# A change to a kernel

A Trainium2 kernel in Tile. Each change is traced through the code before it is run; then its result is given, and at the end why.

## The inputs

From the reference program:

~~~python
D_MODEL = 2048
BATCH = 1
SEQ = 512
DEPTH = 1
DN_HEADS = D_MODEL // 256
DN_HEAD_DIM = 128
DN_DIM = DN_HEADS * DN_HEAD_DIM
CONV_WIDTH = 4
CHUNK = 64
DF_HEADS = D_MODEL // 512
DF_HEAD_DIM = 128
DF_DIM = DF_HEADS * 2 * DF_HEAD_DIM
Q_BLOCK = 128
NUM_BUCKETS = 32
MAX_DISTANCE = 128
D_FF = 4 * D_MODEL
IN_COLS = 4 * DN_DIM + 2 * DN_HEADS + 3 * DF_DIM
MIX_WIDTH = DN_DIM + DF_DIM
kernel_name = "hybrid_gdn_diffattn_block"
_drawn_inputs = setup_inputs
def setup_inputs(seed: int = 0) -> dict:
    key = jax.random.key(seed)
    ks = jax.random.split(key, 20)
    f32 = jnp.float32
    nrm = lambda k, shape, s: jax.random.normal(k, shape, f32) * s
    x = jax.random.normal(ks[0], (BATCH, SEQ, D_MODEL), f32)
    attn_norm = 1.0 + nrm(ks[1], (DEPTH, D_MODEL), 0.02)
    w_in = nrm(ks[2], (DEPTH, D_MODEL, IN_COLS), D_MODEL ** -0.5)
    conv_w = nrm(ks[3], (DEPTH, CONV_WIDTH, 3 * DN_DIM), CONV_WIDTH ** -0.5)
    a_log = jnp.log(jax.random.uniform(ks[4], (DEPTH, DN_HEADS), f32, 1.0, 16.0))
    dt = jnp.exp(jax.random.uniform(ks[5], (DEPTH, DN_HEADS), f32, math.log(1e-3), math.log(1e-1)))
    dt_bias = dt + jnp.log(-jnp.expm1(-dt))
    dn_norm = 1.0 + nrm(ks[6], (DEPTH, DN_HEAD_DIM), 0.02)
    lambda_q1 = nrm(ks[7], (DEPTH, DF_HEAD_DIM), 0.1)
    lambda_k1 = nrm(ks[8], (DEPTH, DF_HEAD_DIM), 0.1)
    lambda_q2 = nrm(ks[9], (DEPTH, DF_HEAD_DIM), 0.1)
    lambda_k2 = nrm(ks[10], (DEPTH, DF_HEAD_DIM), 0.1)
    df_norm = 1.0 + nrm(ks[11], (DEPTH, 2 * DF_HEAD_DIM), 0.02)
    rel_bias = nrm(ks[12], (NUM_BUCKETS, DF_HEADS), 0.2)
    w_o = nrm(ks[13], (DEPTH, MIX_WIDTH, D_MODEL), MIX_WIDTH ** -0.5)
    mlp_norm = 1.0 + nrm(ks[14], (DEPTH, D_MODEL), 0.02)
    w_up = nrm(ks[15], (DEPTH, D_MODEL, D_FF), D_MODEL ** -0.5)
    w_down = nrm(ks[16], (DEPTH, D_FF, D_MODEL), D_FF ** -0.5)
    final_norm = 1.0 + nrm(ks[17], (D_MODEL,), 0.02)
    return {"x": x, "attn_norm": attn_norm, "w_in": w_in, "conv_w": conv_w,
            "a_log": a_log, "dt_bias": dt_bias, "dn_norm": dn_norm,
            "lambda_q1": lambda_q1, "lambda_k1": lambda_k1,
            "lambda_q2": lambda_q2, "lambda_k2": lambda_k2, "df_norm": df_norm,
            "rel_bias": rel_bias, "w_o": w_o, "mlp_norm": mlp_norm,
            "w_up": w_up, "w_down": w_down, "final_norm": final_norm}
def setup_inputs(seed=0):
    import zlib
    import numpy as np
    out = dict(_drawn_inputs(seed))
    spreads = {}
    factors = {'dn_norm': 7.644,
     'lambda_k1': 3.53,
     'lambda_q2': 3.444,
     'df_norm': 5.601,
     'mlp_norm': 3.393,
     'final_norm': 2.819}
    for name, (base, spread) in spreads.items():
        noise = np.random.default_rng([zlib.crc32(name.encode()), seed]).standard_normal(out[name].shape)
        drawn = base * np.exp(spread * noise) if base else spread * noise
        out[name] = __import__('jax').numpy.asarray(drawn.astype(out[name].dtype))
    for name, factor in factors.items():
        out[name] = (out[name] * factor).astype(out[name].dtype)
    return out
~~~

## The kernel

This version passes the check below. Parts that the changes do not touch are left out, as marked.

~~~python
import math
from contextlib import ExitStack, nullcontext
import numpy as np
import concourse.bass as bass
import concourse.tile as tile
from concourse import mybir
from concourse._compat import with_exitstack
from concourse.masks import make_identity
F32 = mybir.dt.float32
F32R = mybir.dt.float32r
AF = mybir.ActivationFunctionType
ALU = mybir.AluOpType
AX = mybir.AxisListType.X
P = 128
S = 512
NT = S // P
D = 2048
KD = D // P
NH = 8
NF = 4
DFF = 8192
NB = 32
NEG = -1.0e30
@with_exitstack
def hybrid_block(ctx: ExitStack, tc: tile.TileContext, x, attn_norm, w_in, conv_w, a_log, dt_bias,
                 dn_norm, lq1, lk1, lq2, lk2, df_norm, rel_bias, w_o, mlp_norm, w_up, w_down,
                 final_norm, onehot, out):
    nc = tc.nc
    V, A, G, T = nc.vector, nc.scalar, nc.gpsimd, nc.tensor
    cp = ctx.enter_context(tc.tile_pool(name="cp", bufs=1))
    mp = ctx.enter_context(tc.tile_pool(name="mp", bufs=1))
    bp = ctx.enter_context(tc.tile_pool(name="bp", bufs=1))
    dp = ctx.enter_context(tc.tile_pool(name="dp", bufs=1, space=bass.MemoryType.DRAM))
    ps = ctx.enter_context(tc.tile_pool(name="ps", bufs=8, space=bass.MemoryType.PSUM))
    BUFS = {"g": 21, "u": 16, "raw": 7, "hi": 3, "lo": 3}
    uid = [0]
    def big(tag, shape, dt=F32, nm=None):
        uid[0] += 1
        return bp.tile(shape, dt, tag=tag, bufs=BUFS[tag], name=f"{nm or tag}_{uid[0]}")
    def small(n, nm="sm", dt=F32):
        uid[0] += 1
        return mp.tile([P, n], dt, tag=f"small{n}", bufs=8, name=f"{nm}_{uid[0]}")
    def bank():
        uid[0] += 1
        return ps.tile([P, 512], F32, tag="p", bufs=8, name=f"p_{uid[0]}")
    acc = sps = bank
    def flat(t):
        return t.rearrange("p c s -> p (c s)")
    def quad(t):
        return t.rearrange("p (c s) -> p c s", c=NT)
    xt = []
    for t in range(NT):
        row = []
        for i in range(2):
            z = big("g", [P, 2, 512], nm="x")
            (nc.sync if i else A).dma_start(out=flat(z), in_=x[0, t * P:(t + 1) * P, i * 1024:(i + 1) * 1024])
            row += [z[:, 0, :], z[:, 1, :]]
        xt.append(row)
    ident = cp.tile([P, P], F32, name="ident")
    make_identity(nc, ident)
    ones = cp.tile([P, P], F32, name="ones")
    G.memset(ones, 1.0)
    upper = cp.tile([P, P], F32, name="upper")
    G.affine_select(upper, ones, [[1, P]], ALU.is_ge, 0.0, base=0, channel_multiplier=-1)
    slow = cp.tile([P, P], F32, name="slow")
    G.affine_select(slow, ones, [[-1, P]], ALU.is_gt, 0.0, base=0, channel_multiplier=1)
    flip = cp.tile([P, P], F32, name="flip")
    G.affine_select(flip, ones, [[1, P]], ALU.is_equal, 0.0, base=-(P - 1), channel_multiplier=1)
    mhalf = cp.tile([P, 16], F32, name="mhalf")
    G.memset(mhalf, -0.5)
    vrow = cp.tile([39, P], F32, name="vrow")
# ... lines 72 to 74 left out
    crow = cp.tile([96, P], F32, name="crow")
# ... lines 76 to 78 left out
    vec = cp.tile([P, 39], F32, name="vec")
# ... lines 80 to 82 left out
    cw = cp.tile([P, 96], F32, name="cw")
    V.tensor_scalar(cw, pc[:, 0:96], 0.5, None, op0=ALU.mult)
    g_attn, g_mlp, g_dn = vec[:, 0:16], vec[:, 16:32], vec[:, 32:33]
    g_df = cp.tile([P, 2], F32, name="g_df")
    lam_init = 0.8 - 0.6 * math.exp(-0.3 * 0)
    V.tensor_scalar(g_df, vec[:, 33:35], 1.0 - lam_init, None, op0=ALU.mult)
    alb = cp.tile([P, 16], F32, name="alb")
    A.dma_start(out=alb[:, 0:8], in_=bass.AP(a_log.tensor, a_log.offset, [[0, P], [1, 8]]))
    A.dma_start(out=alb[:, 8:16], in_=bass.AP(dt_bias.tensor, dt_bias.offset, [[0, P], [1, 8]]))
    ea = cp.tile([P, 8], F32, name="ea")
    A.activation(ea, alb[:, 0:8], AF.Exp)
    lp = cp.tile([P, 2], F32, name="lp")
    V.tensor_mul(lp[:, 0:1], vec[:, 35:36], vec[:, 36:37])
    V.tensor_mul(lp[:, 1:2], vec[:, 37:38], vec[:, 38:39])
    plam = sps()
    T.matmul(plam[:, 0:2], lhsT=ones, rhs=lp, start=True, stop=True)
    le = cp.tile([P, 2], F32, name="le")
    A.activation(le, plam[:, 0:2], AF.Exp)
    lam = cp.tile([P, 1], F32, name="lam")
    V.scalar_tensor_tensor(lam, le[:, 0:1], lam_init, le[:, 1:2], op0=ALU.add, op1=ALU.subtract)
    rb = cp.tile([P, NF], F32, name="rb")
    G.memset(rb, 0.0)
    G.memset(rb[32:33, :], NEG)
    A.dma_start(out=rb[0:NB, :], in_=rel_bias)
    oh = big("g", [P, 383], nm="oh")
    A.dma_start(out=oh, in_=onehot)
    prb = sps()
    T.matmul(prb[:NF, :383], lhsT=rb, rhs=oh, start=True, stop=True)
    rrow = big("g", [NF, 383], nm="rrow")
    V.tensor_copy(rrow, prb[:NF, :383])
    rscr = dp.tile([NF, 383], F32, name="rscr")
    A.dma_start(out=rscr, in_=rrow)
    def rsqrt(dst, src, n, scale, eps):
        t = small(n, "rs")
        G.tensor_scalar(t, src, scale, eps, op0=ALU.mult, op1=ALU.add)
        G.tensor_tensor(dst, t, mhalf[:, 0:n], op=ALU.pow)
    def load_w(src, shape, chain=True):
        raw = big("raw", [P, int(np.prod(shape[1:]))])
        with tc.issue_after(last_load[0].ins) if last_load[0] else nullcontext():
            d = nc.sync.dma_start(out=raw.rearrange("p (k n) -> p k n", k=shape[1]), in_=src)
        if chain:
            last_load[0] = d
        return raw
    last_load = [None]
    def parts(raw, k, tags=("hi", "lo")):
        n = raw.shape[1]
        hi, lo = (big(t, [P, n], F32R) for t in tags)
        A.activation(hi, raw, AF.Copy)
        V.tensor_sub(lo, raw, hi.bitcast(F32))
        return tuple(z.rearrange("p (k n) -> p k n", k=k) for z in (hi, lo))
    def split(src, shape, tags=("hi", "lo")):
        return parts(load_w(src, shape), shape[1], tags)
    def split_rows(psrc, scale):
        u = big("u", [P, 2, 512], F32R)
        hi, lo = u[:, 0, :], u[:, 1, :]
        if scale is None:
            A.activation(hi, psrc, AF.Copy)
            V.tensor_sub(lo, psrc, hi.bitcast(F32))
        else:
            A.activation(hi, psrc, AF.Identity, scale=scale)
            V.scalar_tensor_tensor(lo, psrc, scale, hi.bitcast(F32), op0=ALU.mult, op1=ALU.subtract)
        return hi, lo
    def to_feature_major(rows, rstd, scales):
        r = []
        for q in range(4):
            rq = []
            for t in range(NT):
                if t % 2 == 0:
                    z = big("g", [P, 2, 512], nm="un")
                V.tensor_scalar(z[:, t % 2, :], rows[t][q], rstd[t], None, op0=ALU.mult)
                rq.append(z[:, t % 2, :])
            for k in range(4 * q, 4 * q + 4):
                pt = bank()
                for t in range(NT):
                    T.transpose(pt[:, t * P:(t + 1) * P], rq[t][:, (k % 4) * P:(k % 4 + 1) * P], ident)
                r.append(split_rows(pt, scales[:, k:k + 1]))
        return r
    def sumsq(src, col, on_act):
        junk = big("g", [P, 512], nm="junk")
        if on_act:
            A.activation(junk, src, AF.Square, accum_out=col)
        else:
            V.scalar_tensor_tensor(junk, src, 1.0, src, op0=ALU.mult, op1=ALU.mult, accum_out=col)
    def rms_col(ss, eps):
        tot = small(1, "tot")
        V.tensor_reduce(tot, ss, axis=AX, op=ALU.add)
        rs = small(1, "rstd")
        rsqrt(rs, tot, 1, 1.0 / D, eps)
        return rs
    def rms_rows(rows, eps, on_act=(True, True, True, True)):
        r = []
        for t in range(NT):
            ss = small(4, "ss")
            for q in range(4):
                sumsq(rows[t][q], ss[:, q:q + 1], on_act[q])
            r.append(rms_col(ss, eps))
        return r
    def cols_steps(po, w, col, act):
        for u in range(2):
            hi, lo = split(w[u * 1024:(u + 1) * 1024, col:col + P].rearrange("(k p) n -> p k n", p=P), [P, 8, P])
            for j in range(8):
                k = u * 8 + j
                ah, al = act[k]
                T.matmul(po, lhsT=hi[:, j, :], rhs=ah, start=k == 0, stop=False)
                T.matmul(po, lhsT=hi[:, j, :], rhs=al, start=False, stop=False)
                T.matmul(po, lhsT=lo[:, j, :], rhs=ah, start=False, stop=k == KD - 1)
            yield
    def gemm_cols(w, col, act):
        po = acc()
        for _ in cols_steps(po, w, col, act):
            pass
        return po
    def gemm_rows(w, row0, nk, col, n, act):
        po = [acc() for _ in range(NT)]
        per = max(j for j in range(1, 1024 // n + 1) if nk % j == 0)
        for u in range(nk // per):
            r0 = row0 + u * per * P
            hi, lo = split(w[r0:r0 + per * P, col:col + n].rearrange("(k p) n -> p k n", p=P), [P, per, n])
            for j in range(per):
                k = u * per + j
                ah, al = act[k]
                for t in range(NT):
                    o = po[t][:, 0:n]
                    st = slice(t * P, (t + 1) * P)
                    T.matmul(o, lhsT=ah[:, st], rhs=hi[:, j, :], start=k == 0, stop=False)
                    T.matmul(o, lhsT=ah[:, st], rhs=lo[:, j, :], start=False, stop=False)
                    T.matmul(o, lhsT=al[:, st], rhs=hi[:, j, :], start=False, stop=k == nk - 1)
        return po
    uT = to_feature_major(xt, rms_rows(xt, 1e-6, (True, False, True, False)), g_attn)
    W = w_in[0]
    C_Z, C_DQ, C_DK, C_DV = 3072, 4112, 5136, 6160
    sz = [big("g", [P, 2, NT, P], nm="sz") for _ in range(4)]
    ab = cp.tile([P, NT, 16], F32, name="ab")
    for lo_h, nh in ((0, 3), (3, 3), (6, 2)):
        n = nh * P + (16 if lo_h == 6 else 0)
        po = gemm_rows(W, 0, KD, C_Z + lo_h * P, n, uT)
        for t in range(NT):
            th = big("g", [P, nh * P], nm="th")
            A.activation(th, po[t][:, 0:nh * P], AF.Tanh, scale=0.5)
            for i in range(nh):
                hd = lo_h + i
                V.scalar_tensor_tensor(sz[hd // 2][:, hd % 2, t, :], th[:, i * P:(i + 1) * P], 1.0,
                                       po[t][:, i * P:(i + 1) * P], op0=ALU.add, op1=ALU.mult)
            if lo_h == 6:
                V.tensor_copy(ab[:, t, :], po[t][:, nh * P:nh * P + 16])
    NS = NH * NT
    beta = cp.tile([P, NH, NT], F32, name="beta")
    gg = cp.tile([P, NH, NT], F32, name="gg")
    bv = ab[:, :, 0:8].rearrange("p t h -> p h t")
    av = ab[:, :, 8:16].rearrange("p t h -> p h t")
    def s32(nm):
        uid[0] += 1
        return mp.tile([P, NH, NT], F32, tag="s32", bufs=6, name=f"{nm}_{uid[0]}")
# ... lines 236 to 251 left out
    for c in (13, 11, 9, 7, 5, 3, 1):
        V.tensor_mul(dd, dd, s2)
        V.tensor_scalar(dd, dd, 1.0 / c, None, op0=ALU.add)
    V.scalar_tensor_tensor(dd, ex, 2.0, dd, op0=ALU.mult, op1=ALU.mult)
    V.tensor_scalar(xa, xa, 0.0, None, op0=ALU.max)
    V.tensor_add(dd, dd, xa)
    V.scalar_tensor_tensor(gg, dd, -1.0, ea.unsqueeze(2).to_broadcast([P, NH, NT]), op0=ALU.mult, op1=ALU.mult)
    ggf = gg.rearrange("p h t -> p (h t)")
    dec = cp.tile([P, 3, NH, NT], F32, name="dec")
    for i, m in enumerate((upper, slow, ones)):
        pg = sps()
        T.matmul(pg[:, 0:NS], lhsT=m, rhs=ggf, start=True, stop=True)
        A.activation(dec[:, i].rearrange("p h t -> p (h t)"), pg[:, 0:NS], AF.Exp)
    def conv_silu(po, tile_i, dst):
        z = big("g", [P, 2, 512], nm="cv")
        c, th = z[:, 0, :], z[:, 1, :]
        A.activation(c, po, AF.Identity, scale=cw[:, 72 + tile_i:73 + tile_i])
        for sft in (1, 2, 3):
            j = 3 - sft
            V.scalar_tensor_tensor(c[:, sft:], po[:, 0:512 - sft], cw[:, 24 * j + tile_i:24 * j + tile_i + 1],
                                   c[:, sft:], op0=ALU.mult, op1=ALU.add)
        A.activation(th, c, AF.Tanh)
        V.scalar_tensor_tensor(dst, quad(th), 1.0, quad(c), op0=ALU.add, op1=ALU.mult)
    def bc(col, n=P):
        return col.unsqueeze(2).to_broadcast([P, NT, n])
    def b4(nm):
        return big("g", [P, 8, P], nm=nm)
    def delta_proj(b):
        heads = (2 * b, 2 * b + 1)
        h0 = heads[0]
        hs = slice(h0, h0 + 2)
        kq = []
        vT = b4("vT")
        for i, hd in enumerate(heads):
            t = b4("kq").rearrange("p (c a) s -> p c a s", a=2)
            conv_silu(gemm_cols(W, 1024 + hd * P, uT), 8 + hd, t[:, :, 0, :])
            conv_silu(gemm_cols(W, hd * P, uT), hd, t[:, :, 1, :])
            conv_silu(gemm_cols(W, 2048 + hd * P, uT), 16 + hd, vT[:, 4 * i:4 * i + 4, :])
            kq.append(t)
        idx = [(i, c, 4 * i + c) for i in range(2) for c in range(NT)]
        nrm = small(16, "nrm")
        dm, pT = b4("dm"), b4("pT")
# ... lines 294 to 329 left out
        G.affine_select(pT, pT, [[0, 8], [1, P]], ALU.is_ge, 0.0, base=0, channel_multiplier=-1)
        for i in range(2):
            for c2 in range(2):
                pq = sps()
                n = 4 * i + 2 * c2
                for e in range(2):
                    c = 2 * c2 + e
                    T.matmul(pq[:, e * 256:(e + 1) * 256], lhsT=kq[i][:, c, 0, :],
                             rhs=kq[i][:, c, :, :].rearrange("p a s -> p (a s)"), start=True, stop=True)
                    V.scalar_tensor_tensor(dm[:, n + e, :], pq[:, e * 256:e * 256 + P], bkn2[:, n + e:n + e + 1],
                                           dm[:, n + e, :], op0=ALU.mult, op1=ALU.mult)
                V.tensor_tensor(pT[:, n:n + 2, :], pq.rearrange("p (a b s) -> p a b s", a=2, b=2)[:, :, 1, :],
                                pT[:, n:n + 2, :], op=ALU.mult)
        mscr = dp.tile([8, 4, 32, 32], F32, name=f"mscr_{h0}")
        tscr = dp.tile([8, 4, 32, 32], F32, name=f"tscr_{h0}")
        for b in range(4):
            A.dma_start(out=mscr[:, b].rearrange("c r s -> r c s"), in_=dm[32 * b:32 * b + 32, :, 32 * b:32 * b + 32])
        L = big("raw", [P, 1024], nm="L")
        for r in range(4):
            A.dma_start(out=L[32 * r:32 * r + 32, :], in_=mscr.rearrange("c b r s -> (c b) (r s)"))
        V.memset(L[:, 0:1024:33], -1.0)
        Lv = L.rearrange("p (r s) -> p r s", r=32)
        work = big("raw", [P, 4, 256], nm="X")
        X = work[:, 0, :].rearrange("p (r s) -> p r s", r=8)
        G.memset(X, 0.0)
        for r in range(4):
            G.memset(X[32 * r:32 * r + 32].rearrange("p r s -> p (r s)")[:, 8 * r:8 * r + 232:33], 1.0)
        for c in range(30, -1, -1):
            n = 32 - c
            tmp = work[:, 1 + c % 2, 0:8 * n].rearrange("p (r s) -> p r s", r=8)
            V.tensor_tensor(tmp, X[:, :, c:32], Lv[:, c:32, c].unsqueeze(1).to_broadcast([P, 8, n]), op=ALU.mult)
            V.tensor_reduce(X[:, :, c:c + 1], tmp, axis=AX, op=ALU.add, negate=True)
        tw = tscr.rearrange("c b (q r) s -> q (c b) (r s)", q=4)
        for r in range(4):
            A.dma_start(out=tw[r], in_=X[32 * r:32 * r + 32].rearrange("p r s -> p (r s)"))
        return dict(heads=heads, kq=kq, vb=vT, dm=dm, pT=pT, tscr=tscr, nbe=nbe, qn=qn1)
    def delta_scan(heads, kq, vb, dm, pT, tscr, nbe, qn):
        t0 = b4("t0")
# ... lines 368 to 370 left out
        ut = b4("ut")
# ... lines 372 to 377 left out
        R = b4("R")
# ... lines 379 to 410 left out
        for i, hd in enumerate(heads):
# ... lines 412 to 417 left out
        for c in range(NT):
            w = b4("scan")
            for i, hd in enumerate(heads):
# ... lines 421 to 436 left out
                if c < NT - 1:
# ... lines 438 to 443 left out
                    state[i] = S1
                p4 = sps()
                T.matmul(p4[:, 0:P], lhsT=pT[:, n, :], rhs=y, start=True, stop=True)
                if c == 0:
                    A.activation(o[:, n, :], p4[:, 0:P], AF.Copy)
                else:
                    V.tensor_add(o[:, n, :], p4[:, 0:P], o[:, n, :])
                A.activation(junk, o[:, n, :], AF.Square, accum_out=oss[:, n:n + 1])
        q2, fac = small(8, "q2"), small(8, "fac")
        V.tensor_mul(q2, qn, qn)
        V.tensor_mul(q2, q2, oss)
        rsqrt(fac, q2, 8, 1.0 / P, 1e-6)
        V.scalar_tensor_tensor(fac, fac, 0.5, qn, op0=ALU.mult, op1=ALU.mult)
        yt = big("g", [P, 2, 512], nm="yt")
        for i, hd in enumerate(heads):
            for c in range(NT):
                n = 4 * i + c
                V.scalar_tensor_tensor(o[:, n, :], o[:, n, :], fac[:, n:n + 1], sz[hd // 2][:, i, c, :], op0=ALU.mult, op1=ALU.mult)
            py = sps()
            for c in range(NT):
                T.transpose(py[:, c * P:(c + 1) * P], o[:, 4 * i + c, :], ident)
            A.activation(yt[:, i, :], py, AF.Identity, scale=g_dn)
        nc.sync.dma_start(out=yscr[heads[0] // 2], in_=flat(yt))
    yscr = [dp.tile([P, 1024], F32, name=f"yscr_{i}") for i in range(KD // 2)]
    before = None
    for b in range(NH // 2):
        now = delta_proj(b)
        if before:
            delta_scan(**before)
        before = now
    delta_scan(**before)
    def attention(hd, vt, voff):
        qT, kT = big("g", [P, 2, 512], nm="dq"), big("g", [P, 2, 512], nm="dk")
        for m in range(2):
            A.activation(kT[:, m, :], gemm_cols(W, C_DK + (2 * hd + m) * P, uT), AF.Copy)
            A.activation(qT[:, m, :], gemm_cols(W, C_DQ + (2 * hd + m) * P, uT), AF.Copy, scale=P ** -0.5)
        on = big("g", [P, NT, 256], nm="on")
        for i in range(NT):
            nk = (i + 1) * P
            far = max(nk - 256, 0)
            bs = bias[:, hd, 256 - (nk - far):256]
            ee, sm = big("g", [P, 2, 512], nm="e"), []
            for m in range(2):
                pl = sps()
                T.matmul(pl[:, 0:nk], lhsT=qT[:, m, i * P:(i + 1) * P], rhs=kT[:, m, 0:nk], start=True, stop=True)
                e = ee[:, m, :]
                V.tensor_add(e[:, far:nk], pl[:, far:nk], bs)
                if far:
                    A.activation(e[:, 0:far], pl[:, 0:far], AF.Copy)
                nm = small(1, "nm")
                V.tensor_reduce(nm, e[:, 0:nk], axis=AX, op=ALU.max, negate=True)
                s = small(1, "s")
                A.activation(e[:, 0:nk], e[:, 0:nk], AF.Exp, bias=nm, accum_out=s)
                sm.append(s)
            rs = [small(1, "r0"), small(1, "r1")]
            V.reciprocal(rs[0], sm[0])
            V.reciprocal(rs[1], sm[1])
            nl = small(1, "nl")
            V.scalar_tensor_tensor(nl, rs[1], -1.0, sm[0], op0=ALU.mult, op1=ALU.mult)
            V.tensor_mul(nl, nl, lam)
            V.scalar_tensor_tensor(ee[:, 0, 0:nk], ee[:, 1, 0:nk], nl, ee[:, 0, 0:nk], op0=ALU.mult, op1=ALU.add)
            pt = sps()
            for kb in range(i + 1):
                T.transpose(pt[:, kb * P:(kb + 1) * P], ee[:, 0, kb * P:(kb + 1) * P], ident)
            z = big("g", [P, 2, 512], nm="at")
            at, junk = z[:, 0, :], z[:, 1, 0:256]
            A.activation(at[:, 0:nk], pt[:, 0:nk], AF.Copy)
            po = sps()
            for kb in range(i + 1):
                T.matmul(po[:, 0:256], lhsT=at[:, kb * P:(kb + 1) * P], rhs=vt[kb][:, voff:voff + 256],
                         start=kb == 0, stop=kb == i)
            ot = on[:, i, :]
            A.activation(ot, po[:, 0:256], AF.Identity, scale=rs[0])
            ss = small(1, "ss1")
            A.activation(junk, ot, AF.Square, accum_out=ss)
            rstd = small(1, "rstd1")
            rsqrt(rstd, ss, 1, 1.0 / 256, 1e-5)
            V.tensor_scalar(ot, ot, rstd, None, op0=ALU.mult)
        yt = big("g", [P, 2, 512], nm="yt")
        for f in range(2):
            py = sps()
            for i in range(NT):
                T.transpose(py[:, i * P:(i + 1) * P], on[:, i, f * P:(f + 1) * P], ident)
            A.activation(yt[:, f, :], py, AF.Identity, scale=g_df[:, f:f + 1])
        nc.sync.dma_start(out=yscr[NH // 2 + hd], in_=flat(yt))
    bias = None
    for pair in range(2):
        po = gemm_rows(W, 0, KD, C_DV + pair * 512, 512, uT)
        vt = []
        for t in range(NT):
            if t % 2 == 0:
                z = big("g", [P, 2, 512], nm="dv")
            A.activation(z[:, t % 2, :], po[t], AF.Copy)
            vt.append(z[:, t % 2, :])
        if bias is None:
            hank = big("raw", [P, 2, 512], nm="hank")
            with tc.issue_after(last_load[0].ins):
                nc.sync.dma_start(out=hank.rearrange("p i (a b) -> p (i a) b", a=2),
                                  in_=bass.AP(rscr.tensor, rscr.offset, [[1, P], [383, NF], [1, 256]]))
            bias = big("g", [P, NF, 256], nm="bias")
            for i in range(2):
                pb = bank()
                T.matmul(pb, lhsT=flip, rhs=hank[:, i, :], start=True, stop=True)
                V.tensor_copy(bias[:, 2 * i:2 * i + 2, :].rearrange("p a b -> p (a b)"), pb)
        attention(2 * pair, vt, 0)
        attention(2 * pair + 1, vt, 256)
    def half_tile():
        return big("g", [P, 2, 2, 256], nm="hf")
    def two(src):
        z = big("g", [P, 2, 2, 256], F32R, nm="op")
        A.activation(z[:, 0], src, AF.Copy)
        V.tensor_sub(z[:, 1], src, z[:, 0].bitcast(F32))
        return z[:, 0], z[:, 1]
    def seven_steps(left, f):
        a11, a21, a12, a22 = left[0][:, 0], left[0][:, 1], left[1][:, 0], left[1][:, 1]
        f["a12"] = two(a12)
        yield
        f["a11"] = two(a11)
        z = big("g", [P, 2, 2, 256], nm="s12")
        s1, s2 = z[:, 0], z[:, 1]
        V.tensor_add(s1, a21, a22)
        yield
# ... lines 566 to 579 left out
        yield
    def product(bank, fac, wts, first, last_):
        (ah, al), (bh, bl) = fac, wts
        for k in range(2):
            for t in range(2):
                st = slice(t * P, (t + 1) * P)
                T.matmul(bank[t], lhsT=ah[:, k, st], rhs=bh[:, k, :], start=first and k == 0, stop=False, skip_group_check=True)
                T.matmul(bank[t], lhsT=ah[:, k, st], rhs=bl[:, k, :], start=False, stop=False, skip_group_check=True)
                T.matmul(bank[t], lhsT=al[:, k, st], rhs=bh[:, k, :], start=False, stop=last_ and k == 1, skip_group_check=True)
    def block_steps(f, w, row0, rows):
        for p in range(2):
            def quarter(i, j):
                r0, c0 = row0 + 256 * i, 1024 * j + 512 * p
                return load_w(w[r0:r0 + 256, c0:c0 + 512].rearrange("(k p) n -> p k n", p=P), [P, 2, 512])
            def add(bank, half, cg, op=ALU.add):
                for t in range(2):
                    dst = rows[2 * half + t][cg]
                    if op == ALU.add:
                        V.tensor_add(dst, bank[t], dst)
                    else:
                        V.tensor_sub(dst, dst, bank[t])
            def pair():
                return [acc(), acc()]
            b21, b11, b12, b22 = quarter(1, 0), quarter(0, 0), quarter(0, 1), quarter(1, 1)
            Y = pair()
            product(Y, f["a12"], parts(b21, 2), True, True)
            add(Y, 0, p)
            yield
            X = pair()
            product(X, f["a11"], parts(b11, 2), True, False)
            add(X, 0, p)
            yield
            t1 = b11
            V.tensor_sub(t1, b12, b11)
            Z = pair()
            product(Z, f["s1"], parts(t1, 2), True, False)
            add(Z, 1, p + 2)
            yield
            t2 = t1
            V.tensor_sub(t2, b22, t1)
            product(X, f["s2"], parts(t2, 2), False, False)
            add(X, 0, p + 2)
            yield
            product(Z, f["s4"], parts(b22, 2), False, True)
            add(Z, 0, p + 2)
            yield
            t3 = b12
            V.tensor_sub(t3, b22, b12)
            product(X, f["s3"], parts(t3, 2), False, True)
            add(X, 1, p)
            add(X, 1, p + 2)
            yield
            t4 = b21
            V.tensor_sub(t4, t2, b21)
            Y = pair()
            product(Y, f["a22"], parts(t4, 2), True, True)
            add(Y, 1, p, ALU.subtract)
            yield
    mixT = []
    for b in range(KD // 2):
        yt = load_w(yscr[b].rearrange("p (k n) -> p k n", k=2), [P, 2, 512], b < 6).rearrange("p (k n) -> p k n", k=2)
        mixT += [split_rows(yt[:, k, :], None) for k in range(2)]
    h = [[None] * 4 for _ in range(NT)]
    ss = [small(4, "ss") for _ in range(NT)]
    for cgp in range(4):
        po = gemm_rows(w_o[0], 0, KD, cgp * 512, 512, mixT)
        for i in range(2):
            xr = load_w(x[0, 2 * i * P:2 * (i + 1) * P, cgp * 512:(cgp + 1) * 512].rearrange("(t p) n -> p t n", p=P), [P, 2, 512])
            for t in (2 * i, 2 * i + 1):
                if cgp % 2 == 0:
                    z = big("g", [P, 2, 512], nm="h")
                    h[t][cgp], h[t][cgp + 1] = z[:, 0, :], z[:, 1, :]
                V.tensor_add(h[t][cgp], po[t], xr[:, (t % 2) * 512:(t % 2 + 1) * 512])
                sumsq(h[t][cgp], ss[t][:, cgp:cgp + 1], True)
    uT = to_feature_major(h, [rms_col(ss[t], 1e-6) for t in range(NT)], g_mlp)
    NBLK = DFF // 512
    def up_steps(b, j, left):
        z = half_tile()
        for k in range(2):
            po = sps()
            yield from cols_steps(po, w_up[0], (4 * b + 2 * j + k) * P, uT)
            r = big("g", [P, 512], nm="relu")
            A.activation(r, po, AF.Relu)
            A.activation(z[:, :, k, :], r.rearrange("p (i s) -> p i s", i=2), AF.Square)
        left.append(z)
    def run(g, n=None):
        for i, _ in enumerate(g):
            if n is not None and i + 1 >= n:
                return
    def up(b, j):
        return up_steps(b, j, lefts[b]) if b < NBLK else iter(())
    lefts = [[] for _ in range(NBLK)]
    facs = [{} for _ in range(NBLK)]
# ... lines 673 to 676 left out
    for b in range(NBLK - 2):
        down = block_steps(facs[b], w_down[0], 512 * b, h)
        for p in range(2):
            ups = up(b + 1, 1) if p == 0 else up(b + 2, 0)
            fac = seven_steps(lefts[b + 1], facs[b + 1]) if p == 1 else iter(())
            for i in range(7):
                next(down)
                next(fac, None)
                if i % 2 == 0:
                    next(ups, None)
            run(ups)
    gfin = []
    for i in range(2):
        z = big("raw", [P, 2, 512], nm="gfin")
        with tc.issue_after(last_load[0].ins):
            nc.sync.dma_start(out=flat(z), in_=bass.AP(final_norm.tensor, final_norm.offset + i * 1024, [[0, P], [1, 1024]]))
        gfin += [z[:, 0, :], z[:, 1, :]]
    down = block_steps(facs[NBLK - 2], w_down[0], 512 * (NBLK - 2), h)
    ups = up(NBLK - 1, 1)
    for i in range(7):
        next(down)
        if i % 2 == 0:
            next(ups, None)
    run(ups)
    lft = lefts[NBLK - 1]
    fac = [[two(lft[j][:, i]) for i in range(2)] for j in range(2)]
    wts = {}
    def plain_steps(t):
        for cg in range(4):
            po = bank()
            for j in range(2):
                if (cg, j) not in wts:
                    r0 = 512 * (NBLK - 1) + 256 * j
                    wts[cg, j] = split(w_down[0, r0:r0 + 256, cg * 512:(cg + 1) * 512].rearrange("(k p) n -> p k n", p=P),
                                       [P, 2, 512], ("u", "u"))
                bh, bl = wts[cg, j]
                ah, al = fac[j][t // 2]
                st = slice((t % 2) * P, (t % 2 + 1) * P)
                for k in range(2):
                    T.matmul(po, lhsT=ah[:, k, st], rhs=bh[:, k, :], start=j == 0 and k == 0, stop=False)
                    T.matmul(po, lhsT=ah[:, k, st], rhs=bl[:, k, :], start=False, stop=False)
                    T.matmul(po, lhsT=al[:, k, st], rhs=bh[:, k, :], start=False, stop=j == 1 and k == 1)
            V.tensor_add(h[t][cg], po, h[t][cg])
            yield
    steps = [plain_steps(t) for t in range(NT)]
    for i in range(7):
        next(down)
        next(steps[0 if i < 4 else 1], None)
    for _ in down:
        pass
    for t in range(NT):
        run(steps[t])
        ss = small(4, "ss")
        for q in range(4):
            sumsq(h[t][q], ss[:, q:q + 1], True)
            V.tensor_mul(h[t][q], h[t][q], gfin[q])
        rs = rms_col(ss, 1e-6)
        for q in range(4):
            if q % 2:
                A.activation(h[t][q], h[t][q], AF.Copy, scale=rs)
            else:
                V.tensor_scalar(h[t][q], h[t][q], rs, None, op0=ALU.mult)
            nc.sync.dma_start(out=out[0, t * P:(t + 1) * P, q * 512:(q + 1) * 512], in_=h[t][q])
def _onehot():
    import math as m
    oh = np.zeros((128, 383), np.float32)
    for t in range(383):
        rel = 255 - t
        if rel < 0:
            oh[32, t] = 1.0
            continue
        b = rel if rel < 16 else min(31, 16 + int(m.log(rel / 16) / m.log(8) * 16))
        oh[b, t] += 1.0
        oh[31, t] -= 1.0
    return oh
_INS = ['x', 'attn_norm', 'w_in', 'conv_w', 'a_log', 'dt_bias', 'dn_norm', 'lambda_q1', 'lambda_k1',
        'lambda_q2', 'lambda_k2', 'df_norm', 'rel_bias', 'w_o', 'mlp_norm', 'w_up', 'w_down', 'final_norm']
def kernel(**inputs):
# ... lines 755 to 758 left out
    for name in _INS + ["onehot"]:
        a = _onehot() if name == "onehot" else np.ascontiguousarray(inputs[name])
        arrays[f"in_{name}_dram"] = a
        args.append(nc.dram_tensor(f"in_{name}_dram", a.shape, mybir.dt.from_np(a.dtype), kind="ExternalInput").ap())
    args.append(nc.dram_tensor("out_0_dram", (1, S, D), F32, kind="ExternalOutput").ap())
# ... lines 764 to 768 left out
~~~

## The check

Each version is built for the chip and then run in the instruction-level simulator with its race detector on. The run must end, and the outputs must be finite and agree with the reference within bounds. A version can fail by a data race, a semaphore race, a deadlock, NaN or inf, wrong values, a read of memory that it has not written, or a refusal by the build. The simulator fills memory that was never written with NaN and refuses most reads of bytes that still belong to an earlier tile. Tile gives a tile its slot at its first write; tiles of one tag take their slots in the order in which the code first writes them, while other ready work may be reordered; a deadlock over slots is found when the kernel is built.

## Change 1, to the kernel above

~~~diff
--- before.py
+++ after.py
@@ -31,8 +31,8 @@
     mp = ctx.enter_context(tc.tile_pool(name="mp", bufs=1))
     bp = ctx.enter_context(tc.tile_pool(name="bp", bufs=1))
     dp = ctx.enter_context(tc.tile_pool(name="dp", bufs=1, space=bass.MemoryType.DRAM))
-    ps = ctx.enter_context(tc.tile_pool(name="ps", bufs=8, space=bass.MemoryType.PSUM))
-    BUFS = {"g": 21, "u": 16, "raw": 7, "hi": 3, "lo": 3}
+    ps = ctx.enter_context(tc.tile_pool(name="ps", bufs=1, space=bass.MemoryType.PSUM))
+    BUFS = {"p": 11, "w": 9, "m": 2, "u": 16, "raw": 6, "hi": 3, "lo": 3}
     uid = [0]
     def big(tag, shape, dt=F32, nm=None):
         uid[0] += 1
@@ -40,10 +40,13 @@
     def small(n, nm="sm", dt=F32):
         uid[0] += 1
         return mp.tile([P, n], dt, tag=f"small{n}", bufs=8, name=f"{nm}_{uid[0]}")
+    def acc():
+        uid[0] += 1
+        return ps.tile([P, 512], F32, tag="acc", bufs=4, name=f"acc_{uid[0]}")
     def bank():
         uid[0] += 1
-        return ps.tile([P, 512], F32, tag="p", bufs=8, name=f"p_{uid[0]}")
-    acc = sps = bank
+        return ps.tile([P, 512], F32, tag="s", bufs=4, name=f"s_{uid[0]}")
+    sps = bank
     def flat(t):
         return t.rearrange("p c s -> p (c s)")
     def quad(t):
@@ -52,7 +55,7 @@
     for t in range(NT):
         row = []
         for i in range(2):
-            z = big("g", [P, 2, 512], nm="x")
+            z = big("p", [P, 2, 512], nm="x")
             (nc.sync if i else A).dma_start(out=flat(z), in_=x[0, t * P:(t + 1) * P, i * 1024:(i + 1) * 1024])
             row += [z[:, 0, :], z[:, 1, :]]
         xt.append(row)
@@ -104,11 +107,11 @@
     G.memset(rb, 0.0)
     G.memset(rb[32:33, :], NEG)
     A.dma_start(out=rb[0:NB, :], in_=rel_bias)
-    oh = big("g", [P, 383], nm="oh")
+    oh = big("m", [P, 383], nm="oh")
     A.dma_start(out=oh, in_=onehot)
     prb = sps()
     T.matmul(prb[:NF, :383], lhsT=rb, rhs=oh, start=True, stop=True)
-    rrow = big("g", [NF, 383], nm="rrow")
+    rrow = big("m", [NF, 383], nm="rrow")
     V.tensor_copy(rrow, prb[:NF, :383])
     rscr = dp.tile([NF, 383], F32, name="rscr")
     A.dma_start(out=rscr, in_=rrow)
@@ -148,7 +151,7 @@
             rq = []
             for t in range(NT):
                 if t % 2 == 0:
-                    z = big("g", [P, 2, 512], nm="un")
+                    z = big("w", [P, 2, 512], nm="un")
                 V.tensor_scalar(z[:, t % 2, :], rows[t][q], rstd[t], None, op0=ALU.mult)
                 rq.append(z[:, t % 2, :])
             for k in range(4 * q, 4 * q + 4):
@@ -158,7 +161,7 @@
                 r.append(split_rows(pt, scales[:, k:k + 1]))
         return r
     def sumsq(src, col, on_act):
-        junk = big("g", [P, 512], nm="junk")
+        junk = big("m", [P, 512], nm="junk")
         if on_act:
             A.activation(junk, src, AF.Square, accum_out=col)
         else:
@@ -192,15 +195,17 @@
         for _ in cols_steps(po, w, col, act):
             pass
         return po
-    def gemm_rows(w, row0, nk, col, n, act):
-        po = [acc() for _ in range(NT)]
+    def gemm_rows(w, row0, nk, col, n, act, banks=acc):
+        po = [banks() for _ in range(NT)]
         per = max(j for j in range(1, 1024 // n + 1) if nk % j == 0)
         for u in range(nk // per):
             r0 = row0 + u * per * P
+            if callable(act):
+                act(u * per)
             hi, lo = split(w[r0:r0 + per * P, col:col + n].rearrange("(k p) n -> p k n", p=P), [P, per, n])
             for j in range(per):
                 k = u * per + j
-                ah, al = act[k]
+                ah, al = act(k) if callable(act) else act[k]
                 for t in range(NT):
                     o = po[t][:, 0:n]
                     st = slice(t * P, (t + 1) * P)
@@ -211,13 +216,13 @@
     uT = to_feature_major(xt, rms_rows(xt, 1e-6, (True, False, True, False)), g_attn)
     W = w_in[0]
     C_Z, C_DQ, C_DK, C_DV = 3072, 4112, 5136, 6160
-    sz = [big("g", [P, 2, NT, P], nm="sz") for _ in range(4)]
+    sz = [big("w", [P, 2, NT, P], nm="sz") for _ in range(4)]
     ab = cp.tile([P, NT, 16], F32, name="ab")
     for lo_h, nh in ((0, 3), (3, 3), (6, 2)):
         n = nh * P + (16 if lo_h == 6 else 0)
-        po = gemm_rows(W, 0, KD, C_Z + lo_h * P, n, uT)
+        po = gemm_rows(W, 0, KD, C_Z + lo_h * P, n, uT, bank if lo_h == 3 else acc)
         for t in range(NT):
-            th = big("g", [P, nh * P], nm="th")
+            th = big("w", [P, nh * P], nm="th")
             A.activation(th, po[t][:, 0:nh * P], AF.Tanh, scale=0.5)
             for i in range(nh):
                 hd = lo_h + i
@@ -263,7 +268,7 @@
         T.matmul(pg[:, 0:NS], lhsT=m, rhs=ggf, start=True, stop=True)
         A.activation(dec[:, i].rearrange("p h t -> p (h t)"), pg[:, 0:NS], AF.Exp)
     def conv_silu(po, tile_i, dst):
-        z = big("g", [P, 2, 512], nm="cv")
+        z = big("p", [P, 2, 512], nm="cv")
         c, th = z[:, 0, :], z[:, 1, :]
         A.activation(c, po, AF.Identity, scale=cw[:, 72 + tile_i:73 + tile_i])
         for sft in (1, 2, 3):
@@ -275,7 +280,7 @@
     def bc(col, n=P):
         return col.unsqueeze(2).to_broadcast([P, NT, n])
     def b4(nm):
-        return big("g", [P, 8, P], nm=nm)
+        return big("p" if nm in ("kq", "vT", "dm", "pT") else "w", [P, 8, P], nm=nm)
     def delta_proj(b):
         heads = (2 * b, 2 * b + 1)
         h0 = heads[0]
@@ -344,12 +349,12 @@
         tscr = dp.tile([8, 4, 32, 32], F32, name=f"tscr_{h0}")
         for b in range(4):
             A.dma_start(out=mscr[:, b].rearrange("c r s -> r c s"), in_=dm[32 * b:32 * b + 32, :, 32 * b:32 * b + 32])
-        L = big("raw", [P, 1024], nm="L")
+        L = big("m", [P, 1024], nm="L")
         for r in range(4):
             A.dma_start(out=L[32 * r:32 * r + 32, :], in_=mscr.rearrange("c b r s -> (c b) (r s)"))
         V.memset(L[:, 0:1024:33], -1.0)
         Lv = L.rearrange("p (r s) -> p r s", r=32)
-        work = big("raw", [P, 4, 256], nm="X")
+        work = big("m", [P, 4, 256], nm="X")
         X = work[:, 0, :].rearrange("p (r s) -> p r s", r=8)
         G.memset(X, 0.0)
         for r in range(4):
@@ -454,7 +459,7 @@
         V.tensor_mul(q2, q2, oss)
         rsqrt(fac, q2, 8, 1.0 / P, 1e-6)
         V.scalar_tensor_tensor(fac, fac, 0.5, qn, op0=ALU.mult, op1=ALU.mult)
-        yt = big("g", [P, 2, 512], nm="yt")
+        yt = ut.rearrange("p (i c) s -> p i (c s)", i=2)
         for i, hd in enumerate(heads):
             for c in range(NT):
                 n = 4 * i + c
@@ -463,7 +468,7 @@
             for c in range(NT):
                 T.transpose(py[:, c * P:(c + 1) * P], o[:, 4 * i + c, :], ident)
             A.activation(yt[:, i, :], py, AF.Identity, scale=g_dn)
-        nc.sync.dma_start(out=yscr[heads[0] // 2], in_=flat(yt))
+        nc.sync.dma_start(out=yscr[heads[0] // 2], in_=yt.rearrange("p i s -> p (i s)"))
     yscr = [dp.tile([P, 1024], F32, name=f"yscr_{i}") for i in range(KD // 2)]
     before = None
     for b in range(NH // 2):
@@ -473,16 +478,16 @@
         before = now
     delta_scan(**before)
     def attention(hd, vt, voff):
-        qT, kT = big("g", [P, 2, 512], nm="dq"), big("g", [P, 2, 512], nm="dk")
+        qT, kT = big("p", [P, 2, 512], nm="dq"), big("p", [P, 2, 512], nm="dk")
         for m in range(2):
             A.activation(kT[:, m, :], gemm_cols(W, C_DK + (2 * hd + m) * P, uT), AF.Copy)
             A.activation(qT[:, m, :], gemm_cols(W, C_DQ + (2 * hd + m) * P, uT), AF.Copy, scale=P ** -0.5)
-        on = big("g", [P, NT, 256], nm="on")
+        on = big("w", [P, NT, 256], nm="on")
         for i in range(NT):
             nk = (i + 1) * P
             far = max(nk - 256, 0)
             bs = bias[:, hd, 256 - (nk - far):256]
-            ee, sm = big("g", [P, 2, 512], nm="e"), []
+            ee, sm = big("w", [P, 2, 512], nm="e"), []
             for m in range(2):
                 pl = sps()
                 T.matmul(pl[:, 0:nk], lhsT=qT[:, m, i * P:(i + 1) * P], rhs=kT[:, m, 0:nk], start=True, stop=True)
@@ -505,7 +510,7 @@
             pt = sps()
             for kb in range(i + 1):
                 T.transpose(pt[:, kb * P:(kb + 1) * P], ee[:, 0, kb * P:(kb + 1) * P], ident)
-            z = big("g", [P, 2, 512], nm="at")
+            z = big("w", [P, 2, 512], nm="at")
             at, junk = z[:, 0, :], z[:, 1, 0:256]
             A.activation(at[:, 0:nk], pt[:, 0:nk], AF.Copy)
             po = sps()
@@ -519,28 +524,28 @@
             rstd = small(1, "rstd1")
             rsqrt(rstd, ss, 1, 1.0 / 256, 1e-5)
             V.tensor_scalar(ot, ot, rstd, None, op0=ALU.mult)
-        yt = big("g", [P, 2, 512], nm="yt")
+        yt = big("w", [P, 2, 512], nm="yt")
         for f in range(2):
             py = sps()
             for i in range(NT):
                 T.transpose(py[:, i * P:(i + 1) * P], on[:, i, f * P:(f + 1) * P], ident)
             A.activation(yt[:, f, :], py, AF.Identity, scale=g_df[:, f:f + 1])
-        nc.sync.dma_start(out=yscr[NH // 2 + hd], in_=flat(yt))
+        nc.sync.dma_start(out=yscr[NH // 2 + hd], in_=yt.rearrange("p i s -> p (i s)"))
     bias = None
     for pair in range(2):
         po = gemm_rows(W, 0, KD, C_DV + pair * 512, 512, uT)
         vt = []
         for t in range(NT):
             if t % 2 == 0:
-                z = big("g", [P, 2, 512], nm="dv")
+                z = big("p", [P, 2, 512], nm="dv")
             A.activation(z[:, t % 2, :], po[t], AF.Copy)
             vt.append(z[:, t % 2, :])
         if bias is None:
-            hank = big("raw", [P, 2, 512], nm="hank")
+            hank = big("m", [P, 2, 512], nm="hank")
             with tc.issue_after(last_load[0].ins):
                 nc.sync.dma_start(out=hank.rearrange("p i (a b) -> p (i a) b", a=2),
                                   in_=bass.AP(rscr.tensor, rscr.offset, [[1, P], [383, NF], [1, 256]]))
-            bias = big("g", [P, NF, 256], nm="bias")
+            bias = big("p", [P, NF, 256], nm="bias")
             for i in range(2):
                 pb = bank()
                 T.matmul(pb, lhsT=flip, rhs=hank[:, i, :], start=True, stop=True)
@@ -548,9 +553,9 @@
         attention(2 * pair, vt, 0)
         attention(2 * pair + 1, vt, 256)
     def half_tile():
-        return big("g", [P, 2, 2, 256], nm="hf")
+        return big("p", [P, 2, 2, 256], nm="hf")
     def two(src):
-        z = big("g", [P, 2, 2, 256], F32R, nm="op")
+        z = big("w", [P, 2, 2, 256], F32R, nm="op")
         A.activation(z[:, 0], src, AF.Copy)
         V.tensor_sub(z[:, 1], src, z[:, 0].bitcast(F32))
         return z[:, 0], z[:, 1]
@@ -559,7 +564,7 @@
         f["a12"] = two(a12)
         yield
         f["a11"] = two(a11)
-        z = big("g", [P, 2, 2, 256], nm="s12")
+        z = big("m", [P, 2, 2, 256], nm="s12")
         s1, s2 = z[:, 0], z[:, 1]
         V.tensor_add(s1, a21, a22)
         yield
@@ -598,20 +603,18 @@
                         V.tensor_add(dst, bank[t], dst)
                     else:
                         V.tensor_sub(dst, dst, bank[t])
-            def pair():
-                return [acc(), acc()]
             b21, b11, b12, b22 = quarter(1, 0), quarter(0, 0), quarter(0, 1), quarter(1, 1)
-            Y = pair()
+            Y = [bank(), bank()]
             product(Y, f["a12"], parts(b21, 2), True, True)
             add(Y, 0, p)
             yield
-            X = pair()
+            X = [acc(), acc()]
             product(X, f["a11"], parts(b11, 2), True, False)
             add(X, 0, p)
             yield
             t1 = b11
             V.tensor_sub(t1, b12, b11)
-            Z = pair()
+            Z = [acc(), acc()]
             product(Z, f["s1"], parts(t1, 2), True, False)
             add(Z, 1, p + 2)
             yield
@@ -631,23 +634,26 @@
             yield
             t4 = b21
             V.tensor_sub(t4, t2, b21)
-            Y = pair()
+            Y = [bank(), bank()]
             product(Y, f["a22"], parts(t4, 2), True, True)
             add(Y, 1, p, ALU.subtract)
             yield
-    mixT = []
-    for b in range(KD // 2):
-        yt = load_w(yscr[b].rearrange("p (k n) -> p k n", k=2), [P, 2, 512], b < 6).rearrange("p (k n) -> p k n", k=2)
-        mixT += [split_rows(yt[:, k, :], None) for k in range(2)]
+    mixT = {}
+    def mix(k):
+        if k not in mixT:
+            yt = load_w(yscr[k // 2].rearrange("p (k n) -> p k n", k=2), [P, 2, 512]).rearrange("p (k n) -> p k n", k=2)
+            for i in range(2):
+                mixT[k + i] = split_rows(yt[:, i, :], None)
+        return mixT[k]
     h = [[None] * 4 for _ in range(NT)]
     ss = [small(4, "ss") for _ in range(NT)]
     for cgp in range(4):
-        po = gemm_rows(w_o[0], 0, KD, cgp * 512, 512, mixT)
+        po = gemm_rows(w_o[0], 0, KD, cgp * 512, 512, mix, bank if cgp % 2 else acc)
         for i in range(2):
             xr = load_w(x[0, 2 * i * P:2 * (i + 1) * P, cgp * 512:(cgp + 1) * 512].rearrange("(t p) n -> p t n", p=P), [P, 2, 512])
             for t in (2 * i, 2 * i + 1):
                 if cgp % 2 == 0:
-                    z = big("g", [P, 2, 512], nm="h")
+                    z = big("p", [P, 2, 512], nm="h")
                     h[t][cgp], h[t][cgp + 1] = z[:, 0, :], z[:, 1, :]
                 V.tensor_add(h[t][cgp], po[t], xr[:, (t % 2) * 512:(t % 2 + 1) * 512])
                 sumsq(h[t][cgp], ss[t][:, cgp:cgp + 1], True)
@@ -658,7 +664,7 @@
         for k in range(2):
             po = sps()
             yield from cols_steps(po, w_up[0], (4 * b + 2 * j + k) * P, uT)
-            r = big("g", [P, 512], nm="relu")
+            r = big("m", [P, 512], nm="relu")
             A.activation(r, po, AF.Relu)
             A.activation(z[:, :, k, :], r.rearrange("p (i s) -> p i s", i=2), AF.Square)
         left.append(z)
@@ -685,12 +691,6 @@
                 if i % 2 == 0:
                     next(ups, None)
             run(ups)
-    gfin = []
-    for i in range(2):
-        z = big("raw", [P, 2, 512], nm="gfin")
-        with tc.issue_after(last_load[0].ins):
-            nc.sync.dma_start(out=flat(z), in_=bass.AP(final_norm.tensor, final_norm.offset + i * 1024, [[0, P], [1, 1024]]))
-        gfin += [z[:, 0, :], z[:, 1, :]]
     down = block_steps(facs[NBLK - 2], w_down[0], 512 * (NBLK - 2), h)
     ups = up(NBLK - 1, 1)
     for i in range(7):
@@ -698,6 +698,12 @@
         if i % 2 == 0:
             next(ups, None)
     run(ups)
+    gfin = []
+    for i in range(2):
+        z = big("m", [P, 2, 512], nm="gfin")
+        with tc.issue_after(last_load[0].ins):
+            nc.sync.dma_start(out=flat(z), in_=bass.AP(final_norm.tensor, final_norm.offset + i * 1024, [[0, P], [1, 1024]]))
+        gfin += [z[:, 0, :], z[:, 1, :]]
     lft = lefts[NBLK - 1]
     fac = [[two(lft[j][:, i]) for i in range(2)] for j in range(2)]
     wts = {}
~~~

### Trace

1. Hunks in diff order.
- `ps` default and `BUFS`: tag `g` (21) becomes `p` 11, `w` 9, `m` 2; `raw` goes 7 to 6.
- `acc()` and `bank()`: PSUM tag `p` (8) becomes `acc` (4) and `s` (4); `sps = bank`.
- `x` goes to `p`; `oh`, `rrow` to `m`; `un` to `w`; the `junk` of `sumsq` to `m`.
- `gemm_rows` takes `banks` and a callable `act`; `sz`, `th` to `w`; group `lo_h == 3` uses `bank`.
- `cv` to `p`; `b4` sends `kq`, `vT`, `dm`, `pT` to `p`, other names to `w`; `L`, `X` from `raw` to `m`.
- `delta_scan`: `yt` becomes a view of `ut`; the store flattens it.
- Attention: `dq`, `dk`, `dv`, `bias` to `p`; `on`, `e`, `at`, `yt` to `w`; `hank` to `m`.
- `hf` to `p`; `op` to `w`; `s12` to `m`.
- `block_steps`: `Y` from `bank()`, `X` and `Z` from `acc()`.
- `mixT` becomes lazy through `mix`; w_o groups alternate banks; `h` to `p`; `relu` to `m`.
- `gfin` moves from `raw`, before the last `block_steps`, to `m`, after `run(ups)`.

2. Does the memory still fit? Full-width tiles of these tags take 4096 bytes per partition. Before: 21+16+7+3+3 = 50 slots, 204800 bytes. After: 11+9+2+16+6+3+3 = 50 slots, the same 204800 bytes. PSUM is 4+4 = 8 banks of 2 KiB, which is all that the Trainium skill's PSUM page gives. The space is unchanged.

3. Tag `p` at the start: `x` is 8 tiles, under 11. In `delta_proj` each head pair keeps two `kq`, `vT`, `dm`, `pT`, which is 5 tiles. With `before` alive that is 10, plus one `cv` = 11. Before the third projection, `delta_scan(**before)` has been issued for pair 0, so its 5 tiles can be released. The count closes exactly at 11. In attention `bias` (1), `dv` (2), `dq`, `dk` (2) make 5, with overlap from the next head still under 11.

4. Tag `p` in the MLP: `h` is 2 tiles per row block, 8 in all. Three slots remain for `hf`. `up(b + 1, 1)` makes the second half of block b+1 while its first half is alive, and `up(b + 2, 0)` makes one more: 3 halves. The next second half reuses slots once `seven_steps(lefts[b + 1], ...)` has read the older two. Some of the reading lines of `seven_steps` are left out, so the exact release is not printed; nothing printed exceeds 11.

5. Tag `w`: `un` uses 2 tiles per q and releases them. `sz` holds 4 from the z projection on, with `th` transient beside them. `delta_scan` adds `t0`, `ut`, `R`, `scan` and perhaps others on left-out lines, so that sum cannot be formed. Attention uses `on`, `e`, `at`, `yt`, each short lived. The last `fac` makes 4 `op` tiles.

6. PSUM split. `gemm_rows` takes 4 banks of one tag, and each group is evacuated right after. In `block_steps`, `X` and `Z` are 2+2 `acc` banks; `Y` takes 2 `s` banks and is added straight to `h`. `up_steps` holds one `s` bank across yields: 1+2 = 3, under 4. `X` of p = 1 waits for `add(X, 1, p + 2)` of p = 0, already written in the code. `plain_steps` takes one `s` bank and completes its use before its yield. Each of these groups owns a whole bank, so a start flag does not clear another group's written bits. This closes.

7. `yt = ut.rearrange("p (i c) s -> p i (c s)", i=2)`: `ut` is [P, 8, P], so `yt[:, i, :]` covers 512 contiguous columns of chunks 4i to 4i+3. The activation writes [P, 512] from `py`, with `py` read after four transposes. If a left-out line made `o` the same bytes, the transposes of chunks 4i.. would still precede this write. The `dma_start` flattens 2x512 to 1024, matching `yscr`. The shape is legal.

8. `mix`: `gemm_rows` calls `act(u * per)`. With n = 512, `per` = 2, so u*per = 0, 2, ..., 14 and k//2 = 0..7. `mixT[k]` and `mixT[k+1]` are filled before `act(k)` reads them. Eight `yscr` tiles were all written, 0-3 by the scans and 4-7 by attention. They give 16 `u` tiles against 16 slots, after the last reader of the old `uT`. Each `yt` load uses one `raw` slot beside the weight load. This closes.

9. Early tag `m`: `oh` then `rrow`, 2 slots, both released after the copy and the store. The `sumsq` junk of the first norm reuses them. `L` and `X` hold both until the `tscr` stores, and no other `m` tile is needed inside that loop. `hank` is freed by two matmuls. `relu` and `s12` share two slots; the uses of `s12` partly lie on left-out lines.

10. Tag `m` at the end. `for i in range(2): z = big("m", [P, 2, 512], nm="gfin")` first-writes two tiles by DMA. With `"m": 2` they hold both slots. Who needs `m` afterwards? The final loop runs `sumsq(h[t][q], ss[:, q:q + 1], True)`, whose first line is `junk = big("m", [P, 512], nm="junk")`. At t = 0, q = 0 the activation writes `junk` and needs a slot. Does a `gfin` tile become free first?

11. The readers of `gfin` are `V.tensor_mul(h[t][q], h[t][q], gfin[q])` for t = 0..3. Tile 0 serves q = 0, 1 and tile 1 serves q = 2, 3. The earliest release is that of tile 0, after the multiply at t = 3, q = 1. That multiply overwrites `h[3][1]`, which `sumsq(h[3][1], ...)` must read before. That sumsq writes its own `junk`, 14th in order after the junk of t = 0, q = 0, and tiles of one tag are first written in code order. So junk(0,0) waits for a `gfin` release, the release waits for mul(3,1), mul(3,1) waits for sumsq(3,1), and sumsq(3,1) waits for junk(0,0) and its successors. That is a cycle.

12. Can reordering open it? Even taken alone, mul(0,0) overwrites `h[0][0]`, which sumsq(0,0) must read first, so no multiply can run in place of its sumsq. Could the junk precede `gfin`? The `gfin` tiles are written earlier in the code, and tag order is kept. In the earlier code `gfin` sat in `raw` and `junk` in `g`, so the two never competed. The cycle stands on every schedule.

13. Weighing. The slot cycle in `m` is certain and is found when the kernel is built, before any value, race or memory read can be simulated. No printed operand or space sum gives an earlier refusal. The tight counts in `w` and the left-out uses of `s12` could only add another block of the same kind. The forecast is a deadlock over the two `m` slots, with `gfin` holding both while the final `junk` waits.

Verdict before the run: it deadlocks (chance of passing: 2 in 100).

### Result

The version deadlocked.

~~~text
DeadlockException: Deadlock detected!
Tile junk_2905_17212 (needed by I-17213, InstActivation from kernel.py::166) is waiting for a slot of tag 'm' of pool 'bp' (bufs=2); all of that tag's slots are held by gfin_2841_16901, gfin_2842_16903.
If the tiles on a line above must be live at the same time, raise bufs= for their tag or give some of them another tag.
  line 770, in kernel: with tile.TileContext(nc) as tc:
~~~

## Trying a fix

Steps 10 to 12 found this fault: `junk_2905_17212` is the junk of the first final `sumsq`, and `gfin_2841_16901` and `gfin_2842_16903` hold both `m` slots. The repair has to keep `gfin` out of `m`; `p` has room there, once the first tile of `lft` is read.

~~~diff
--- before.py
+++ after.py
@@ -701,5 +701,5 @@
     gfin = []
     for i in range(2):
-        z = big("m", [P, 2, 512], nm="gfin")
+        z = big("p", [P, 2, 512], nm="gfin")
         with tc.issue_after(last_load[0].ins):
             nc.sync.dma_start(out=flat(z), in_=bass.AP(final_norm.tensor, final_norm.offset + i * 1024, [[0, P], [1, 1024]]))
~~~

With `gfin` in `p`, both `m` slots serve the final `junk` tiles. Tag `p` has 11 slots: `h` holds 8 and the last block's halves 2. One `gfin` tile takes the eleventh; the other waits until `fac` has read `lft[0]`, which needs no `gfin`. Then no later `p` tile follows. Sizes are equal, so space stays at 204800 bytes. What remains is a second fault, such as a race or wrong values, that the build stop hid; this weighs lightly. Chance of passing: 87 in 100.

The patched version passed the check.

The run confirms that both the build and the simulation complete with `gfin` in `p`; the patched version was not run on a chip. It does not show which release served the second `gfin` load; the wait for `lft[0]` is read from the code. The patch cures the fault for the check and keeps the change's place for `gfin`. The second `gfin` load can now wait on `fac`. The sentence that the repair has to keep `gfin` out of `m` is too strict: a third `m` slot, where space allows, or the final `junk` in another tag with a free slot would break this cycle too.

## Why change 1 failed

A tile gets its slot at its first write, in code order within a tag. So a tag must keep a slot for scratch that comes after its long-lived tiles in that order, where the last reader of those tiles has to wait for the scratch. Here the multiply must wait for the `sumsq` that reads the same `h` and writes the `junk`. That follows from the stated slot order and the failed build. The original kernel was protected because `gfin` used `raw` and `junk` used `g`, so neither could hold the other's slots.

On a chip. The build stops while the instructions are being ordered, so no program exists and nothing reaches a chip.

The trace in hindsight. Steps 10 to 12 decided it, with the right cause and holders. These details are false. Step 6: "`X` of p = 1 waits for `add(X, 1, p + 2)` of p = 0"; `acc` is one tag, and the two `Z` banks, last read by `add(Z, 0, p + 2)` earlier in the code, can serve `X` of p = 1. Step 9: `oh` and `rrow` are "both released after the copy and the store"; the last reader of `oh` is the matmul into `prb`, before the copy. Step 9 again: "`L` and `X` hold both until the `tscr` stores"; the stores read only `X`, and the last reader of `L` is the multiply at c = 0. Step 11: "14th in order after the junk of t = 0, q = 0"; it is the 14th of the final junks, so 13 after the first. None touches the cycle. The doubts over the unseen lines of `seven_steps` (step 4, and `s12` in step 9) and the unformed `w` sum (step 5) are settled for slot deadlock: the patched version keeps the same slot counts and builds, even with `gfin` added to `p`. Step 7 reasoned past an unprinted `o`; the pass agrees in the simulator.

To carry over. When one shared tag is divided into small tags, list for each the tiles that stay live across a loop, and check that a slot remains for every later scratch tile whose writing their last reader must wait for, for instance where the reader overwrites the data the scratch instruction reads. A reader that need not wait for the scratch can run first and free the slot.
